# Constant table loaded in two parts, routing signal split in two, and the closing norm pipelined by token tile

A Trainium2 kernel in raw Bass, reviewed for correctness before it was run.

## The reference

~~~python
import math
import jax, jax.numpy as jnp
from jax import lax
import numpy as np
D_MODEL = 1024
BATCH = 1
SEQ = 256
DEPTH = 2
DEC_BATCH = 8
DEC_SEQ = 1
PAST_LEN = 2048
PAGE_SIZE = 128
N_RET_LAYERS = (DEPTH + 1) // 2
N_HG_LAYERS = DEPTH // 2
RET_HEADS = 4
RET_DK = D_MODEL // RET_HEADS
RET_DV = 2 * D_MODEL // RET_HEADS
RET_QK = RET_HEADS * RET_DK
RET_V = RET_HEADS * RET_DV
HG_EXPAND = 128
HG_HEADS = D_MODEL // HG_EXPAND
HG_DK = HG_EXPAND
HG_DV = D_MODEL // HG_HEADS
HG_W = HG_HEADS * HG_DK
D_FF = 2816
N_EXPERTS = 8
TOP_K = 2
D_FF_EXPERT = 3584
CHUNK = 64
ROPE_THETA = 10000.0
NORM_EPS = 1e-6
GN_EPS = 1e-5
kernel_name = "retnet_hgrn2_hybrid_moe_step"
F32 = jnp.float32
def rmsnorm(x, g, eps=NORM_EPS):
    xf = x.astype(F32)
    y = xf * lax.rsqrt(jnp.mean(xf * xf, axis=-1, keepdims=True) + eps)
    return (y * g.astype(F32)).astype(x.dtype)
def rotary(x, pos):
    half = x.shape[-1] // 2
    inv = jnp.power(ROPE_THETA, -jnp.arange(half, dtype=F32) / half)
    ang = pos[:, None] * inv[None, :]
    cos = jnp.cos(ang)[None, :, None, :]
    sin = jnp.sin(ang)[None, :, None, :]
    x1, x2 = x[..., :half], x[..., half:]
    return jnp.concatenate([x1 * cos - x2 * sin, x2 * cos + x1 * sin], axis=-1)
def to_chunks(a, c):
    b, l = a.shape[0], a.shape[1]
    return jnp.moveaxis(a.reshape(b, l // c, c, *a.shape[2:]), 1, 0)
def from_chunks(a):
    a = jnp.moveaxis(a, 0, 1)
    return a.reshape(a.shape[0], a.shape[1] * a.shape[2], *a.shape[3:])
def retention_scan(q, k, v, s0):
    l, h = q.shape[1], q.shape[2]
    c = math.gcd(l, CHUNK)
    log_gamma = jnp.log1p(-jnp.exp2(-5.0 - jnp.arange(h, dtype=F32)))
    t = jnp.arange(c, dtype=F32)
    rel = t[:, None] - t[None, :]
    causal = rel >= 0
    decay_mask = jnp.where(causal[None], jnp.exp(jnp.where(causal, rel, 0.0)[None] * log_gamma[:, None, None]), 0.0)
    decay_in = jnp.exp((t + 1.0)[:, None] * log_gamma[None, :])
    decay_out = jnp.exp((c - 1.0 - t)[:, None] * log_gamma[None, :])
    decay_chunk = jnp.exp(c * log_gamma)
    def step(s, xs):
        qc, kc, vc = xs
        scores = jnp.einsum('bthd,bshd->bhts', qc, kc) * decay_mask[None]
        o = jnp.einsum('bhts,bshe->bthe', scores, vc) + jnp.einsum('bthd,bhde->bthe', qc * decay_in[None, :, :, None], s)
        s_new = s * decay_chunk[None, :, None, None] + jnp.einsum('bshd,bshe->bhde', kc * decay_out[None, :, :, None], vc)
        return s_new, o
    s_fin, o = lax.scan(step, s0, (to_chunks(q, c), to_chunks(k, c), to_chunks(v, c)))
    return from_chunks(o), s_fin
def hgrn_scan(q, k, logf, i, s0):
    l = q.shape[1]
    c = math.gcd(l, CHUNK)
    tri = jnp.tril(jnp.ones((c, c), dtype=bool))
    def step(s, xs):
        qc, kc, gc, ic = xs
        b = jnp.cumsum(gc, axis=1)
        diff = b[:, :, None] - b[:, None, :]
        w = jnp.exp(jnp.where(tri[None, :, :, None, None], diff, -jnp.inf))
        a = jnp.einsum('bthd,btshd->bhts', qc, w * kc[:, None])
        o = jnp.einsum('bhts,bshe->bthe', a, ic) + jnp.einsum('bthd,bhde->bthe', qc * jnp.exp(b), s)
        b_last = b[:, -1]
        s_new = s * jnp.exp(b_last)[..., None] + jnp.einsum('bshd,bshe->bhde', kc * jnp.exp(b_last[:, None] - b), ic)
        return s_new, o
    xs = (to_chunks(q, c), to_chunks(k, c), to_chunks(logf, c), to_chunks(i, c))
    s_fin, o = lax.scan(step, s0, xs)
    return from_chunks(o), s_fin
def retention_mixer(h, w_in, gn_g, w_out, s0, pos):
    bsz, l, _ = h.shape
    proj = h @ w_in
    q, k, v, g = jnp.split(proj, [RET_QK, 2 * RET_QK, 2 * RET_QK + RET_V], axis=-1)
    q = rotary(q.reshape(bsz, l, RET_HEADS, RET_DK).astype(F32), pos)
    k = rotary(k.reshape(bsz, l, RET_HEADS, RET_DK).astype(F32), pos) * (RET_DK ** -0.5)
    v = v.reshape(bsz, l, RET_HEADS, RET_DV).astype(F32)
    o, s = retention_scan(q, k, v, s0.astype(F32))
    mu = jnp.mean(o, axis=-1, keepdims=True)
    var = jnp.mean(jnp.square(o - mu), axis=-1, keepdims=True)
    on = (o - mu) * lax.rsqrt(var + GN_EPS) * gn_g.astype(F32).reshape(RET_HEADS, RET_DV)
    o = (jax.nn.silu(g.astype(F32)) * on.reshape(bsz, l, RET_V)).astype(h.dtype)
    return o @ w_out, s
def hgrn_mixer(h, w_in, lb, norm_g, w_out, s0):
    bsz, l, _ = h.shape
    proj = h @ w_in
    q, f, i, g = jnp.split(proj, 4, axis=-1)
    q = jax.nn.silu(q.astype(F32)).reshape(bsz, l, HG_HEADS, HG_DK)
    forget = lb[None, None, :] + (1.0 - lb[None, None, :]) * jax.nn.sigmoid(f.astype(F32))
    k = (1.0 - forget).reshape(bsz, l, HG_HEADS, HG_DK)
    logf = jnp.log(forget).reshape(bsz, l, HG_HEADS, HG_DK)
    i = i.astype(F32).reshape(bsz, l, HG_HEADS, HG_DV)
    o, s = hgrn_scan(q, k, logf, i, s0.astype(F32))
    on = o * lax.rsqrt(jnp.mean(o * o, axis=-1, keepdims=True) + NORM_EPS) * norm_g.astype(F32).reshape(HG_HEADS, HG_DV)
    o = (jax.nn.silu(g.astype(F32)) * on.reshape(bsz, l, HG_HEADS * HG_DV)).astype(h.dtype)
    return o @ w_out, s
def swiglu(h, wg, wu, wd):
    return (jax.nn.silu(h @ wg) * (h @ wu)) @ wd
def moe_swiglu(h, router, wg, wu, wd):
    probs = jax.nn.softmax((h @ router).astype(F32), axis=-1)
    vals, idx = lax.top_k(probs, TOP_K)
    vals = vals / jnp.sum(vals, axis=-1, keepdims=True)
    combine = jnp.sum(jax.nn.one_hot(idx, N_EXPERTS, dtype=F32) * vals[..., None], axis=-2)
    out = jnp.zeros(h.shape, F32)
    for e in range(N_EXPERTS):
        out = out + combine[..., e:e + 1] * swiglu(h, wg[e], wu[e], wd[e]).astype(F32)
    return out.astype(h.dtype)
def trunk(x, ret_states, hg_states, pos, state_dtype,
          norm_mix_g, norm_ffn_g, final_norm_g, ret_w_in, ret_gn_g, ret_w_out,
          hg_w_in, hg_lb_param, hg_norm_g, hg_w_out, ffn_w_gate, ffn_w_up, ffn_w_down,
          moe_router, moe_w_gate, moe_w_up, moe_w_down):
    p = jax.nn.softmax(hg_lb_param.astype(F32), axis=0)
    lbs = jnp.cumsum(p, axis=0) - p[0:1]
    new_ret, new_hg = [], []
    for layer in range(DEPTH):
        j = layer // 2
        h = rmsnorm(x, norm_mix_g[layer])
        if layer % 2 == 0:
            out, s = retention_mixer(h, ret_w_in[j], ret_gn_g[j], ret_w_out[j], ret_states[j], pos)
            new_ret.append(s.astype(state_dtype))
        else:
            out, s = hgrn_mixer(h, hg_w_in[j], lbs[layer], hg_norm_g[j], hg_w_out[j], hg_states[j])
            new_hg.append(s.astype(state_dtype))
        x = x + out
        h = rmsnorm(x, norm_ffn_g[layer])
        if layer % 2 == 0:
            x = x + swiglu(h, ffn_w_gate[j], ffn_w_up[j], ffn_w_down[j])
        else:
            x = x + moe_swiglu(h, moe_router[j], moe_w_gate[j], moe_w_up[j], moe_w_down[j])
    return rmsnorm(x, final_norm_g), jnp.stack(new_ret), jnp.stack(new_hg)
def setup_inputs(seed: int = 0) -> dict:
    key = jax.random.key(seed)
    ks = jax.random.split(key, 24)
    nrm = lambda k, shape, s: jax.random.normal(k, shape, F32) * s
    d = D_MODEL
    return {
        "x_prompt": nrm(ks[0], (BATCH, SEQ, d), 1.0),
        "x_sample": nrm(ks[1], (DEC_BATCH, DEC_SEQ, d), 1.0),
        "state_retention": nrm(ks[2], (N_RET_LAYERS, DEC_BATCH, RET_HEADS, RET_DK, RET_DV), 0.1),
        "state_hgrn": nrm(ks[3], (N_HG_LAYERS, DEC_BATCH, HG_HEADS, HG_DK, HG_DV), 0.5),
        "norm_mix_g": 1.0 + nrm(ks[4], (DEPTH, d), 0.02),
        "norm_ffn_g": 1.0 + nrm(ks[5], (DEPTH, d), 0.02),
        "final_norm_g": 1.0 + nrm(ks[6], (d,), 0.02),
        "ret_w_in": nrm(ks[7], (N_RET_LAYERS, d, 2 * RET_QK + 2 * RET_V), d ** -0.5),
        "ret_gn_g": 1.0 + nrm(ks[8], (N_RET_LAYERS, RET_V), 0.02),
        "ret_w_out": nrm(ks[9], (N_RET_LAYERS, RET_V, d), RET_V ** -0.5),
        "hg_w_in": nrm(ks[10], (N_HG_LAYERS, d, 4 * HG_W), d ** -0.5),
        "hg_lb_param": 1.0 + nrm(ks[11], (DEPTH, HG_W), 0.1),
        "hg_norm_g": 1.0 + nrm(ks[12], (N_HG_LAYERS, HG_HEADS * HG_DV), 0.02),
        "hg_w_out": nrm(ks[13], (N_HG_LAYERS, HG_HEADS * HG_DV, d), (HG_HEADS * HG_DV) ** -0.5),
        "ffn_w_gate": nrm(ks[14], (N_RET_LAYERS, d, D_FF), d ** -0.5),
        "ffn_w_up": nrm(ks[15], (N_RET_LAYERS, d, D_FF), d ** -0.5),
        "ffn_w_down": nrm(ks[16], (N_RET_LAYERS, D_FF, d), D_FF ** -0.5),
        "moe_router": nrm(ks[17], (N_HG_LAYERS, d, N_EXPERTS), d ** -0.5),
        "moe_w_gate": nrm(ks[18], (N_HG_LAYERS, N_EXPERTS, d, D_FF_EXPERT), d ** -0.5),
        "moe_w_up": nrm(ks[19], (N_HG_LAYERS, N_EXPERTS, d, D_FF_EXPERT), d ** -0.5),
        "moe_w_down": nrm(ks[20], (N_HG_LAYERS, N_EXPERTS, D_FF_EXPERT, d), D_FF_EXPERT ** -0.5),
    }
def reference(x_prompt, x_sample, state_retention, state_hgrn, norm_mix_g, norm_ffn_g, final_norm_g,
              ret_w_in, ret_gn_g, ret_w_out, hg_w_in, hg_lb_param, hg_norm_g, hg_w_out,
              ffn_w_gate, ffn_w_up, ffn_w_down, moe_router, moe_w_gate, moe_w_up, moe_w_down):
    weights = (norm_mix_g, norm_ffn_g, final_norm_g, ret_w_in, ret_gn_g, ret_w_out,
               hg_w_in, hg_lb_param, hg_norm_g, hg_w_out, ffn_w_gate, ffn_w_up, ffn_w_down,
               moe_router, moe_w_gate, moe_w_up, moe_w_down)
    bp, lp = x_prompt.shape[0], x_prompt.shape[1]
    ls = x_sample.shape[1]
    ret0 = jnp.zeros((N_RET_LAYERS, bp, RET_HEADS, RET_DK, RET_DV), F32)
    hg0 = jnp.zeros((N_HG_LAYERS, bp, HG_HEADS, HG_DK, HG_DV), F32)
    pos_p = jnp.arange(lp, dtype=F32)
    y_prompt, ret_p, hg_p = trunk(x_prompt, ret0, hg0, pos_p, x_prompt.dtype, *weights)
    pos_s = PAST_LEN + jnp.arange(ls, dtype=F32)
    y_sample, ret_s, hg_s = trunk(x_sample, state_retention, state_hgrn, pos_s, state_retention.dtype, *weights)
    return (y_prompt, y_sample, ret_p, ret_s, hg_p, hg_s)
_drawn_inputs = setup_inputs
def setup_inputs(seed=0):
    import zlib
    import numpy as np
    out = dict(_drawn_inputs(seed))
    spreads = {}
    factors = {}
    for name, (base, spread) in spreads.items():
        noise = np.random.default_rng([zlib.crc32(name.encode()), seed]).standard_normal(out[name].shape)
        drawn = base * np.exp(spread * noise) if base else spread * noise
        out[name] = __import__('jax').numpy.asarray(drawn.astype(out[name].dtype))
    for name, factor in factors.items():
        out[name] = (out[name] * factor).astype(out[name].dtype)
    return out
~~~

## The kernel before

This version passed the check below.

Parts that the change does not touch are left out, as marked.

~~~python
from contextlib import ExitStack
import numpy as np
import concourse.bass as bass
from concourse import mybir
ALU = mybir.AluOpType
ACT = mybir.ActivationFunctionType
F32 = mybir.dt.float32
F32R = mybir.dt.float32r
I32 = mybir.dt.int32
U32 = mybir.dt.uint32
AX = mybir.AxisListType
P = 128
D = 1024
KD = D // P
NP_ = 256
NS = 8
NT = NP_ + NS
PAST = 2048
RH, RDK, RDV = 4, 256, 512
HH = 8
FF = 2816
FT = FF // P
NE, FE = 8, 3584
C = 96
ROUNDS = -(-NT // C)
CHUNK = 64
NEPS, GEPS = 1e-6, 1e-5
PIECE = 4096
RING = 7
DRING = 5
EP = 3 * (FE // 512)
FPL = 4
WPL = 3
UNITS = 4
CONST = {}
_at = 0
for _n, _w in (("cos", NT), ("sin", NT), ("dmask", RH * 256), ("dout", 2 * RH), ("ident", P), ("mean_d", P),
               ("mean_gn", P), ("ones", P), ("col_gn", 64), ("col_hg", 64), ("rowsel", 8 * P),
               ("ltri", P), ("slot", C), ("exp8", 8), ("valid", 3), ("reset", NP_), ("lvl", 7 * P), ("eps", 2)):
    CONST[_n] = (_at, _at + _w)
    _at += _w
NCONST = _at
def constants():
    c = np.zeros((P, NCONST), np.float32)
    def put(name, v):
        a, b = CONST[name]
        c[:v.shape[0], a:b] = v.reshape(v.shape[0], -1)
    f = np.float32
    half = RDK // 2
    inv = np.power(f(10000.0), -np.arange(half, dtype=f) / f(half)).astype(f)
    pos = np.concatenate([np.arange(NP_), PAST + np.zeros(NS)]).astype(f)
    ang = (pos[None, :] * inv[:, None]).astype(f)
    put("cos", np.cos(ang))
    put("sin", np.sin(ang))
    lg = np.log1p(-np.exp2(-5.0 - np.arange(RH)))
    s, t = np.arange(P)[:, None], np.arange(P)[None, :]
    scale = RDK ** -0.5
    dm = np.zeros((P, RH, 2, P))
    for h in range(RH):
        dm[:, h, 0] = np.where(t >= s, np.exp(np.maximum(t - s, 0) * lg[h]), 0.0) * scale
        dm[:, h, 1] = np.exp((t + P - s) * lg[h]) * scale
    put("dmask", dm.astype(f))
    do = np.zeros((P, 2, RH))
    for st in range(2):
        for h in range(RH):
# ... lines 66 to 88 left out
GAMMA = [float(np.float32(1.0 - 2.0 ** (-5 - h))) for h in range(RH)]
VEC = {"mix": 0, "ffn": 16, "gn": 32, "hgn": 48, "lb": 56}
NVEC = 72
RWI_ORDER = (0, 2, 4, 5, 1, 3, 6, 7, 8, 9, 10, 11)
QK_TILES = [[4 * g + i for i in range(4)] + [8 + 4 * g + i for i in range(4)] for g in range(2)]
# ... lines 94 to 180 left out
def hybrid_step(nc, ins, outs):
    FILL, BANKS = fills()
    with ExitStack() as ctx:
        def sb(name, shape, dt=F32, scope=ctx):
            return scope.enter_context(nc.sbuf_tensor(name, shape, dt))
        def sem(name):
            return ctx.enter_context(nc.semaphore(name))
# ... lines 188 to 209 left out
        ps = ctx.enter_context(nc.psum_tensor("ps", [P, 8, 512], F32))
        def piece(s):
            return ring[:, s * PIECE:(s + 1) * PIECE]
        def cc(name):
            a, b = CONST[name]
            return cst[:, a:b]
# ... lines 216 to 290 left out
        RB = 10800
# ... lines 292 to 301 left out
        r1 = part(earena, RB + 288, 3, 8)
        reff = part(earena, RB + 312, 3, ROUNDS * 8 + 8)
        wab = part(earena, RB + 440, 3, 4)
        va = part(earena, RB + 452, 2, 3)
        vt = part(earena, RB + 458, 2, 3)
        rowf = part(earena, RB + 464, 2, 3)
        rowi = earena[:, RB + 470:RB + 476].bitcast(U32).rearrange("p (a b) -> p a b", a=2)
        nrf = part(earena, RB + 476, 4)
        nri = earena[:, RB + 480:RB + 481].bitcast(I32)
        red3 = part(earena, RB + 484, 3)
        fsum = part(earena, RB + 488, 3)
        frs = part(earena, RB + 492, 3)
        ya = part(ring, 0, 3, D)
        yb = part(ring, 3072, 3, D)
        yf = part(ring, 6144, 3, D)
        ysq = part(ring, 9216, D)
        v_scr = nc.dram_tensor("v_scr", (NS, 2048), F32)
        i_scr = nc.dram_tensor("i_scr", (NS, D), F32)
        y_scr = nc.dram_tensor("y_scr", (ROUNDS * NE * C, D), F32)
        s_x = sem("tokens_loaded")
        s_c = sem("constants_loaded")
        s_v = sem("vectors_loaded")
        bank_full = [sem(f"bank_full{b}") for b in range(8)]
        bank_free = [sem(f"bank_free{b}") for b in range(8)]
        arrived = [sem(f"piece_arrived{s}") for s in range(DRING)]
        moe_arrived = [sem(f"expert_piece_arrived{s}") for s in range(RING)]
        piece_used = sem("piece_used")
        lb_in = sem("bound_shifted")
        lb_exp = sem("bound_exponentials")
        squares = sem("squares")
        h_ready = sem("h_ready")
# ... lines 333 to 339 left out
        hid_hi_ok = sem("hidden_high")
        hid_ok = sem("hidden_low")
        fw_hi_ok = sem("swiglu_weights_high")
        fw_lo_ok = sem("swiglu_weights_low")
        fw_used = sem("swiglu_weights_used")
        sq_summed = sem("squares_summed")
        pad_ok = sem("pad_rows_cleared")
        e_in = sem("softmax_shifted")
        fin_in = sem("combined")
        fin_mean = sem("final_mean")
        v_stored = sem("v_stored")
        s_store = [sem(f"ret_state_stored{j}") for j in range(2)]
        unit_s = [sem(f"unit_state_in{j}") for j in range(UNITS)]
        unit_v = [sem(f"unit_v_in{j}") for j in range(UNITS)]
        unit_new = sem("unit_updated")
        unit_pe = sem("unit_multiplied")
        unit_out = [sem(f"unit_stored{j}") for j in range(UNITS)]
        sq_ok = sem("o_squares")
        r8_ok = sem("row_rstd_ready")
# ... lines 359 to 365 left out
        hs_store = sem("hgrn_state_stored")
        hu_in = [sem(f"hunit_state_in{j}") for j in range(2)]
        hu_i = [sem(f"hunit_i_in{j}") for j in range(2)]
        hu_new = sem("hunit_updated")
        hu_pe = sem("hunit_multiplied")
        hu_out = [sem(f"hunit_stored{j}") for j in range(2)]
        rt_in = sem("router_loaded")
        e_ok = sem("softmax_exp")
        mask_ok = sem("choice_ready")
        route_ok = sem("routing_ready")
        sel_ok = sem("selection_ready")
        xg_full = sem("gathered")
        xe_ok = sem("expert_x_ready")
        gate_ok = sem("expert_silu_ready")
        hide_ok = sem("expert_hidden_ready")
        hide_hi_ok = sem("expert_hidden_high")
        hide_lo_ok = sem("expert_hidden_low")
        w_hi_ok = sem("down_weights_high")
        w_lo_ok = sem("down_weights_low")
        w_used = sem("down_weights_used")
        y_free = sem("expert_y_copied")
        y_store = sem("expert_y_stored")
        zero_ok = sem("zeros_ready")
        zero_stored = sem("zeros_stored")
        all_stored = sem("all_y_stored")
        ya_in = sem("rows_gathered")
        fin_sq = sem("final_squares")
        fin_std = sem("final_std")
        fin_ok = sem("final_ready")
        out_done = sem("outputs_stored")
        def bank(name, parts=P):
            return ps[0:parts, FILL[name][0], :]
        def filled(eng, name):
            b, k = FILL[name]
            eng.wait_ge(bank_full[b], k + 1)
        def frees(ins, name):
            ins.then_inc(bank_free[FILL[name][0]], 1)
        def freed(eng, name):
            b, k = FILL[name]
            eng.wait_ge(bank_free[b], k + 1)
        rwi = ins["ret_w_in"][0].rearrange("(k p) n -> p k n", p=P)
        rwo = ins["ret_w_out"][0].rearrange("(k p) n -> p k n", p=P)
        fwg = ins["ffn_w_gate"][0].rearrange("(k p) n -> p k n", p=P)
        fwu = ins["ffn_w_up"][0].rearrange("(k p) n -> p k n", p=P)
        fwd = ins["ffn_w_down"][0].rearrange("(k p) n -> p k n", p=P)
        hwi = ins["hg_w_in"][0].rearrange("(k p) n -> p k n", p=P)
        hwo = ins["hg_w_out"][0].rearrange("(k p) n -> p k n", p=P)
        dense = []
        for j in RWI_ORDER:
# ... lines 415 to 423 left out
        HG_ORDER = (1, 2, 0, 3)
# ... lines 425 to 430 left out
        NDENSE = len(dense)
# ... lines 432 to 454 left out
        NB = len(blocks)
# ... lines 456 to 468 left out
        NCH = FE // 512
# ... lines 470 to 482 left out
        def moe_dest(kind, t):
# ... lines 484 to 486 left out
            return v.rearrange("p (e k n) -> p e k n", e=1, k=8)
        ret_in = ins["state_retention"][0].rearrange("b h (k p) e -> b h p k e", p=P)
        ret_out = outs["ret_s"][0].rearrange("b h (k p) e -> b h p k e", p=P)
        ret_pout = outs["ret_p"][0, 0].rearrange("h (k p) e -> h p k e", p=P)
        hg_in = ins["state_hgrn"][0].rearrange("b h d e -> b d h e")
        hg_out = outs["hg_s"][0].rearrange("b h d e -> b d h e")
        hg_pout = outs["hg_p"][0, 0].rearrange("h d e -> d h e")
# ... lines 494 to 498 left out
        def _(sp):
            sp.wait_ge(s_x, 32)
            sp.wait_ge(s_c, 16)
            for n, (name, loads) in enumerate(dense):
                if n >= DRING:
                    filled(sp, last_tile[dense[n - DRING][0]])
                for src, k, w, off in loads:
                    dst = piece(n % DRING)[:, off:off + k * w].rearrange("p (k n) -> p k n", k=k)
                    sp.dma_start(dst, src).then_inc(arrived[n % DRING], 16)
            def reused(e, t):
                prev = t - RING
                if prev < 0:
                    e, prev = e - 1, prev + EP
                kind, c = epieces[prev]
                if kind == "d":
                    sp.wait_ge(w_lo_ok, e * (4 * NCH) + 4 * (c + 1))
                else:
                    sp.wait_ge(piece_used, e * (2 * NCH) + (2 * c + (kind == "u") + 1))
            for t, (kind, c) in enumerate(epieces):
                if t < DRING:
                    filled(sp, last_tile[dense[NDENSE - DRING + t][0]])
                elif t < RING:
                    filled(sp, ("hrs", 7))
                    sp.wait_ge(hs_store, 16)
                    freed(sp, ("kt", 3))
                    for j in range(2):
                        sp.wait_ge(hu_out[j], 16 * (NS // 2))
                else:
                    reused(0, t)
                sp.dma_start(moe_dest(kind, t), moe_source(0, kind, c)).then_inc(moe_arrived[t % RING], 16)
            def expert(e, i):
                for t, (kind, c) in enumerate(epieces):
                    reused(i, t)
                    sp.dma_start(moe_dest(kind, t), moe_source(e, kind, c)).then_inc(moe_arrived[t % RING], 16)
            with sp.Fori(1, NE) as e:
                expert(e, e)
            sp.wait_ge(route_ok, 1)
            rounds = sp.value_load(nri[0:1, 0:1], min_val=1, max_val=ROUNDS)
            with sp.If(rounds > 1):
# ... lines 538 to 541 left out
        def _(pool):
# ... lines 543 to 610 left out
            G = nc.gpsimd
            for b in range(NS):
                S = hunit[b % 2][:, 0, :].rearrange("p (h e) -> p h e", h=8)
                I = hunit[b % 2][:, 1, :].rearrange("p (h e) -> p h e", h=8)
                pool.wait_ge(hu_in[b % 2], 16 * (b // 2 + 1))
                G.tensor_tensor(S, S, fsmp[:, :, b:b + 1].to_broadcast([P, 8, P]), ALU.mult)
                pool.wait_ge(hu_i[b % 2], 16 * (b // 2 + 1))
                link(G.tensor_tensor(I, I, hk[:, :, NP_ + b:NP_ + b + 1].to_broadcast([P, 8, P]), ALU.mult))
                G.tensor_tensor(S, S, I, ALU.add).then_inc(hu_new, 1)
                pool.wait_ge(hu_new, b + 1)
                pool.dma_start(hg_out[b], hunit[b % 2][:, 0, :].rearrange("p (h e) -> p h e", h=8))\
                    .then_inc(hu_out[b % 2], 16)
                if b + 2 < NS:
                    load_i(b + 2)
                    load_h(b + 2)
            pool.wait_ge(all_stored, 1)
            for w, dst in enumerate((ya, yb)):
                for t in range(3):
                    m = P if t < 2 else NS
                    pool.indirect_dma_start(dst[0:m, t, :], None, y_scr[:, :],
                                            bass.IndirectOffsetOnAxis(ap=rowi[0:m, w, t:t + 1], axis=0))\
                        .then_inc(ya_in, 16)
        @block.scalar
        def _(act):
            A = nc.scalar
            steps = [0]
            def link(i):
                steps[0] += 1
                i.then_inc(act_step, 1)
                act.wait_ge(act_step, steps[0])
            act.dma_start(x_in[:, 0:2, :], ins["x_prompt"][0].rearrange("(t p) d -> p t d", p=P)).then_inc(s_x, 16)
            act.dma_start(x_in[0:NS, 2, :], ins["x_sample"].rearrange("b s d -> (b s) d")).then_inc(s_x, 16)
            act.dma_start(cst[:, :], ins["consts"]).then_inc(s_c, 16)
            for src, r, n in ((ins["norm_mix_g"].rearrange("l (k p) -> (l k) p", p=P), VEC["mix"], 16),
                              (ins["norm_ffn_g"].rearrange("l (k p) -> (l k) p", p=P), VEC["ffn"], 16),
                              (ins["ret_gn_g"].rearrange("l (k p) -> (l k) p", p=P), VEC["gn"], 16),
                              (ins["hg_norm_g"].rearrange("l (k p) -> (l k) p", p=P), VEC["hgn"], 8),
                              (ins["hg_lb_param"].rearrange("l (k p) -> (l k) p", p=P), VEC["lb"], 16)):
                act.dma_start(vrow[r:r + n, :], src).then_inc(s_v, 16)
            def norm(n):
                for hf_ in range(2):
                    if n:
# ... lines 653 to 659 left out
                filled(act, ("ms", n))
                frees(A.activation(std[:, :], bank(("ms", n))[:, 0:NT], ACT.Sqrt, bias=eps_n), ("ms", n))
            act.wait_ge(s_c, 16)
            act.wait_ge(lb_in, 1)
            A.activation(lbt[:, 1:3, :], lbt[:, 1:3, :], ACT.Exp).then_inc(lb_exp, 1)
            norm(0)
            for g in range(2):
                for i in range(8 * g, 8 * g + 8):
                    filled(act, ("v", i))
                    if i % 8 >= 2:
                        filled(act, ("vtr", i - 2))
                    elif g:
                        filled(act, ("st", 1, 1))
                    frees(A.copy(tmpT[:, i % 2, :], bank(("v", i))[:, 0:NT]), ("v", i))
                for h in (2 * g, 2 * g + 1):
                    filled(act, ("kdt", h))
                    if h >= 1:
                        filled(act, ("st", h - 1, 1))
                    for st in range(2):
                        i = A.activation(kdec[:, st, :], bank(("kdt", h))[:, 256 * st:256 * st + 256], ACT.Copy,
                                         scale=dout[:, st, h:h + 1])
                    frees(i, ("kdt", h))
                    for j in range(2):
                        filled(act, ("o", h, j))
                        if h == 2 and j == 0:
                            act.wait_ge(v_stored, 32)
                        frees(A.copy(oT[:, 4 * h + 2 * j:4 * h + 2 * j + 2, 0:NP_],
                                     bank(("o", h, j)).rearrange("p (a t) -> p a t", a=2)), ("o", h, j))
                    for j in range(2):
# ... lines 689 to 740 left out
            act.wait_ge(f_ok, 8)
            A.activation(hf[:, :, 0:NP_], hf[:, :, 0:NP_], ACT.Ln).then_inc(logf_ok, 1)
            for i in range(8):
                filled(act, ("hi", i))
# ... lines 745 to 781 left out
            act.wait_ge(h_ready, 32)
            act.dma_start(w_rt, ins["moe_router"][0].rearrange("(k p) e -> p k e", p=P)).then_inc(rt_in, 16)
            act.dma_start(gfin, ins["final_norm_g"].partition_broadcast(P)).then_inc(rt_in, 16)
            for j in range(12):
                filled(act, ("tok", j))
# ... lines 787 to 793 left out
            A.activation(prb, prb, ACT.Exp).then_inc(e_ok, 1)
            act.wait_ge(route_ok, 1)
            rounds = act.value_load(nri[0:1, 0:1], min_val=1, max_val=ROUNDS)
            act.sem_inc(y_free, 1)
            with act.Fori(0, rounds) as r:
                with act.Fori(0, NE) as e:
                    i = r * NE + e
                    for c in range(NCH + 1):
                        if c < NCH:
                            act.wait_ge(piece_used, i * (2 * NCH) + (2 * c + 1))
                            act.wait_ge(hide_ok, i * NCH + (1 + max(c - 1, 0)))
                            A.activation(act_g[:, c % 2, :], ps[:, c % 2, 0:4 * C], ACT.Silu).then_inc(gate_ok, 1)
                        if c:
# ... lines 807 to 812 left out
                        if c < NCH:
                            act.wait_ge(hide_ok, i * NCH + (c + 2))
                            if c == 0:
                                act.wait_ge(w_used, i * (4 * NCH) + 2)
# ... lines 817 to 819 left out
                    A.copy(y_out[0:C, 512:1024], ps[0:C, 5, :]).then_inc(y_free, 1)
                    act.wait_ge(y_free, i + 2)
                    act.dma_start(y_scr[bass.ds(i * C, C), :], y_out[0:C, :]).then_inc(y_store, 16)
                    act.wait_ge(y_store, i * 16 + 16)
            A.copy(frs[:, 0:1], red3[:, 0:1]).then_inc(all_stored, 1)
            for t in range(3):
                m = P if t < 2 else NS
                act.wait_ge(fin_in, t + 1)
                A.activation(ysq[0:m, :], yf[0:m, t, :], ACT.Square, accum_out=fsum[0:m, t:t + 1]).then_inc(fin_sq, 1)
                act.wait_ge(fin_mean, t + 1)
                A.activation(fsum[0:m, t:t + 1], fsum[0:m, t:t + 1], ACT.Sqrt).then_inc(fin_std, 1)
            for t in range(3):
                act.wait_ge(fin_ok, t + 1)
                if t < 2:
                    act.dma_start(outs["y_p"][0, P * t:P * t + P, :], yf[:, t, :]).then_inc(out_done, 16)
                else:
                    act.dma_start(outs["y_s"].rearrange("b s d -> (b s) d"), yf[0:NS, 2, :]).then_inc(out_done, 16)
            act.wait_ge(out_done, 48)
            for s_ in range(2):
                act.wait_ge(s_store[s_], 32)
# ... lines 840 to 843 left out
        def _(dve):
            V = nc.vector
            steps = [0]
            def link(i):
                steps[0] += 1
                i.then_inc(dve_step, 1)
                dve.wait_ge(dve_step, steps[0])
            dve.wait_ge(s_c, 16)
            for j in range(4):
                filled(dve, ("xt", j))
# ... lines 854 to 866 left out
            link(V.tensor_tensor(lbt[:, 3, :], lbt[:, 1, :], lbt[:, 2, :], ALU.add))
            link(V.reciprocal(lbt[:, 4, :], lbt[:, 3, :]))
            link(V.tensor_tensor(lbt[:, 1, :], lbt[:, 1, :], lbt[:, 4, :], ALU.mult))
            link(V.tensor_tensor(lbt[:, 2, :], lbt[:, 2, :], lbt[:, 4, :], ALU.mult))
# ... lines 871 to 874 left out
            def norm(n, gain):
                freed(dve, ("ms", n))
                link(V.reciprocal(rstd[:, :], std[:, :]))
                filled(dve, ("ms", n))
                for k in range(KD):
                    V.scalar_tensor_tensor(out=hT[:, k, :], in0=xT[:, k, :], scalar=vec[:, gain + k:gain + k + 1],
                                           in1=rstd[:, :], op0=ALU.mult, op1=ALU.mult).then_inc(h_ready, 1)
            def residual(kind):
                for i in range(8):
                    filled(dve, (kind, i))
                    frees(V.tensor_tensor(xT[:, i, :], xT[:, i, :], bank((kind, i))[:, 0:NT], ALU.add), (kind, i))
                freed(dve, (kind, 7))
            norm(0, VEC["mix"])
            def rotate(a):
                dst = qT if a < 4 else kT
                t = 2 * (a % 4)
                filled(dve, ("qk", 2 * a))
                filled(dve, ("qk", 2 * a + 1))
                x1, x2 = bank(("qk", 2 * a))[:, 0:NT], bank(("qk", 2 * a + 1))[:, 0:NT]
                if rotated[0]:
                    dve.wait_ge(qk_ready, rotated[0])
                V.tensor_tensor(rot[:, 0, :], x1, cos, ALU.mult)
                V.tensor_tensor(rot[:, 1, :], x2, sin, ALU.mult)
                frees(V.tensor_tensor(rot[:, 2, :], x2, cos, ALU.mult), ("qk", 2 * a + 1))
                frees(V.tensor_tensor(rot[:, 3, :], x1, sin, ALU.mult), ("qk", 2 * a))
                freed(dve, ("qk", 2 * a))
                V.tensor_tensor(dst[:, t, :], rot[:, 0, :], rot[:, 1, :], ALU.subtract)
                V.tensor_tensor(dst[:, t + 1, :], rot[:, 2, :], rot[:, 3, :], ALU.add).then_inc(qk_ready, 1)
                rotated[0] += 1
            def v_rows(i):
# ... lines 905 to 908 left out
            def update(u):
                b, h = unit_of(u)
                j = u % UNITS
                S = unit[:, j, 0:1024]
# ... lines 913 to 957 left out
            freed(dve, ("var", 0))
            V.reciprocal(rstd[0:8, :], std[0:8, :]).then_inc(r8_ok, 1)
            for h in range(RH):
                filled(dve, ("rs", h))
# ... lines 962 to 1020 left out
            T = [bch[:, :, c, CHUNK - 1] for c in range(4)]
# ... lines 1022 to 1026 left out
            def exponents(l):
                if l >= 2:
                    filled(dve, reader(l - 2))
                L = lev[l % 2]
# ... lines 1031 to 1055 left out
            def operands(l):
                dve.wait_ge(lev_exp, l + 1)
                L = lev[l % 2]
# ... lines 1059 to 1065 left out
                else:
                    L = L.rearrange("p (h t) -> p h t", h=8)
# ... lines 1068 to 1106 left out
            freed(dve, ("hvar", 0))
            V.reciprocal(rstd[0:8, :], std[0:8, :]).then_inc(r8_ok, 1)
            for h in range(HH):
                filled(dve, ("hrs", h))
# ... lines 1111 to 1129 left out
            link(V.reduce_sum(red3, prb, AX.X))
            link(V.reciprocal(fsum, red3))
            link(V.tensor_tensor(prb, prb, fsum.unsqueeze(2).to_broadcast([P, 3, 8]), ALU.mult))
            for t in range(3):
                link(V.max(m8[:, t, :], prb[:, t, :]))
                i = V.max_index(ix[:, t, :], m8[:, t, :], prb[:, t, :])
            link(i)
            link(V.tensor_copy(ixf, ix))
            valid = cc("valid")
            for t in range(3):
                V.tensor_scalar(oa[:, t, :], cc("exp8"), ixf[:, t, 0:1], valid[:, t:t + 1], ALU.is_equal, ALU.mult)
                i = V.tensor_scalar(ob[:, t, :], cc("exp8"), ixf[:, t, 1:2], valid[:, t:t + 1], ALU.is_equal, ALU.mult)
            link(i)
            V.tensor_tensor(mm_, oa, ob, ALU.add).then_inc(mask_ok, 1)
            link(V.tensor_tensor(wab[:, :, 2], m8[:, :, 0], m8[:, :, 1], ALU.add))
            link(V.reciprocal(wab[:, :, 3], wab[:, :, 2]))
            V.tensor_tensor(wab[:, :, 0], m8[:, :, 0], wab[:, :, 3], ALU.mult)
            V.tensor_tensor(wab[:, :, 1], m8[:, :, 1], wab[:, :, 3], ALU.mult)
            filled(dve, ("rk", 0))
            frees(V.tensor_copy(rk, bank(("rk", 0))[:, 0:32].rearrange("p (a e) -> p a e", a=4)), ("rk", 0))
            freed(dve, ("rk", 0))
            dve.wait_ge(mask_ok, 1)
            link(V.memset(reff, -1.0))
            for r in range(ROUNDS):
                link(V.tensor_scalar(r1, rk[:, 0:3, :], 1.0 - r * C, None, ALU.add))
                link(V.tensor_tensor(r1, r1, mm_, ALU.mult))
                link(V.tensor_scalar(reff[:, :, 8 * r:8 * r + 8], r1, -1.0, None, ALU.add))
            link(V.reduce_max(nrf[:, 0:1], rk[:, 3, :], AX.X))
            link(V.memset(nrf[:, 1:2], 1.0))
            for r in range(1, ROUNDS):
                link(V.tensor_scalar(nrf[:, 2:3], nrf[:, 0:1], float(r * C), None, ALU.is_gt))
                link(V.tensor_tensor(nrf[:, 1:2], nrf[:, 1:2], nrf[:, 2:3], ALU.add))
            link(V.tensor_copy(nri, nrf[:, 1:2]))
            for w, o in enumerate((oa, ob)):
                link(V.tensor_tensor(r1, rk[:, 0:3, :], o, ALU.mult))
                link(V.reduce_sum(va[:, w, :], r1, AX.X))
                link(V.tensor_scalar(rowf[:, w, :], ixf[:, :, w], float(C), None, ALU.mult))
                link(V.tensor_tensor(rowf[:, w, :], rowf[:, w, :], va[:, w, :], ALU.add))
                for r in range(1, ROUNDS):
                    link(V.tensor_scalar(vt[:, w, :], va[:, w, :], float(r * C), float((NE - 1) * C), ALU.is_ge,
                                         ALU.mult))
                    link(V.tensor_tensor(rowf[:, w, :], rowf[:, w, :], vt[:, w, :], ALU.add))
            V.tensor_copy(rowi, rowf).then_inc(route_ok, 1)
            def select(i):
                for t in range(3):
                    s = V.tensor_scalar(gsel[:, t, :], cc("slot"), reff[:, t, bass.ds(i, 1)], None, ALU.is_equal)
                s.then_inc(sel_ok, 1)
            dve.sem_inc(hide_ok, 1)
            select(0)
            dve.wait_ge(route_ok, 1)
            rounds = dve.value_load(nri[0:1, 0:1], min_val=1, max_val=ROUNDS)
            with dve.Fori(0, rounds) as r:
                with dve.Fori(0, NE) as e:
                    i = r * NE + e
                    dve.wait_ge(xg_full, i + 1)
                    for q in range(2):
                        V.tensor_copy(xe[:, 4 * q:4 * q + 4, :],
                                      ps[:, 6 + q, 0:4 * C].rearrange("p (a s) -> p a s", a=4)).then_inc(xe_ok, 1)
                    select(i + 1)
                    def low_parts(c, js):
                        for j in js:
# ... lines 1191 to 1193 left out
                    for c in range(NCH + 1):
                        if c:
                            low_parts(c - 1, (0, 1))
                        if c < NCH:
                            dve.wait_ge(piece_used, i * (2 * NCH) + (2 * c + 2))
                            dve.wait_ge(gate_ok, i * NCH + (c + 1))
                            V.tensor_tensor(hide[:, c % 2, :], act_g[:, c % 2, :], ps[:, 2 + c % 2, 0:4 * C], ALU.mult)\
                                .then_inc(hide_ok, 1)
                        if c:
                            low_parts(c - 1, (2, 3))
                        if c < NCH:
                            dve.wait_ge(hide_hi_ok, i * NCH + (c + 1))
                            V.tensor_tensor(hide_lo[:, c % 2, :], hide[:, c % 2, :],
                                            hide_hi[:, c % 2, :].bitcast(F32), ALU.subtract).then_inc(hide_lo_ok, 1)
            dve.wait_ge(ya_in, 96)
            for t in range(3):
                m = P if t < 2 else NS
                link(V.scalar_tensor_tensor(out=yf[0:m, t, :], in0=ya[0:m, t, :], scalar=wab[0:m, t, 0:1],
                                            in1=x_tok[0:m, t, :], op0=ALU.mult, op1=ALU.add))
                V.scalar_tensor_tensor(out=yf[0:m, t, :], in0=yb[0:m, t, :], scalar=wab[0:m, t, 1:2],
                                       in1=yf[0:m, t, :], op0=ALU.mult, op1=ALU.add).then_inc(fin_in, 1)
                dve.wait_ge(fin_sq, t + 1)
                V.tensor_scalar(fsum[0:m, t:t + 1], fsum[0:m, t:t + 1], 1.0 / D, NEPS, ALU.mult, ALU.add)\
                    .then_inc(fin_mean, 1)
                dve.wait_ge(fin_std, t + 1)
                link(V.reciprocal(frs[0:m, t:t + 1], fsum[0:m, t:t + 1]))
                V.scalar_tensor_tensor(out=yf[0:m, t, :], in0=yf[0:m, t, :], scalar=frs[0:m, t:t + 1],
                                       in1=gfin[0:m, :], op0=ALU.mult, op1=ALU.mult).then_inc(fin_ok, 1)
        @block.tensor
        def _(pe):
            def claim(name):
                b, k = FILL[name]
                if k:
                    pe.wait_ge(bank_free[b], k)
            def close(ins, name):
                ins.then_inc(bank_full[FILL[name][0]], 1)
            def mm(out, lhsT, rhs, first=True, last=True):
                return nc.tensor.matmul(out, lhsT, rhs, start=first, stop=last)
            pe.wait_ge(s_c, 16)
            pe.wait_ge(s_x, 32)
            for j in range(4):
                claim(("xt", j))
                for a in range(4):
                    k = 4 * (j % 2) + a
                    i = nc.tensor.transpose(bank(("xt", j))[:, P * a:P * a + P], x_in[:, j // 2, P * k:P * k + P], ident)
                close(i, ("xt", j))
            for k in range(KD):
                i = nc.tensor.transpose(bank(("xt", 4))[:, NS * k:NS * k + NS], x_in[0:NS, 2, P * k:P * k + P],
                                        ident[0:NS, 0:NS])
            close(i, ("xt", 4))
            pe.wait_ge(s_v, 80)
# ... lines 1245 to 1252 left out
            def arrive(name):
                pe.wait_ge(arrived[where[name]], need[name])
            def project(name, w, n_norm=None):
                claim(name)
                for k in range(KD):
# ... lines 1258 to 1260 left out
                close(i, name)
            def pview(name, k, off=0, n=None):
                w = (n or PIECE // k) * k
                return piece(where[name])[:, off:off + w].rearrange("p (k n) -> p k n", k=k)
            def to_tokens(kind, src, dst):
                freed(pe, src)
                claim(dst)
# ... lines 1268 to 1316 left out
            LAG = 3
# ... lines 1318 to 1348 left out
                p_ = ("rwi", 8 + i // 4)
                if i % 4 == 0:
                    arrive(p_)
                project(("g", i), pview(p_, 8)[:, :, P * (i % 4):P * (i % 4) + P])
                if i >= LAG:
                    sample_unit(16 + i - LAG)
            for u in range(32 - LAG, 32):
                sample_unit(u)
            freed(pe, ("so", 1))
            for h in range(RH):
                freed(pe, ("o", h, 0))
                freed(pe, ("o", h, 1))
                claim(("mu", h))
                for e in range(4):
                    i = mm(bank(("mu", h))[:, 0:NT], cc("mean_gn"), oT[:, 4 * h + e, :], e == 0, e == 3)
                close(i, ("mu", h))
            claim(("var", 0))
            for h in range(RH):
                pe.wait_ge(sq_ok, h + 1)
                for e in range(4):
                    i = mm(bank(("var", 0), 8)[:, 0:NT], col_gn[:, h, :], sqg[:, e, :], h + e == 0, h + e == 6)
                if h < 3:
                    i.then_inc(sq_summed, 1)
            close(i, ("var", 0))
            pe.wait_ge(r8_ok, 1)
            for h in range(RH):
                claim(("rs", h))
                close(mm(bank(("rs", h))[:, 0:NT], rowsel[0:8, h, :], rstd[0:8, :]), ("rs", h))
            for j in range(4):
                p_ = ("rwo", j)
# ... lines 1379 to 1428 left out
            for l in range(8):
                if l:
                    pe.wait_ge(lev_x, l)
                for j in range(4):
                    name = ("lv", l, j)
                    claim(name)
                    for a in range(4):
                        h, t = 2 * j + a // 2, a % 2
                        if l:
                            L = lev[(l - 1) % 2].rearrange("p (h t) -> p h t", h=8)
# ... lines 1439 to 1456 left out
            L = lev[1].rearrange("p (h t) -> p h t", h=8)
# ... lines 1458 to 1464 left out
            L = lev[0].rearrange("p (n t) -> p n t", t=P)
# ... lines 1466 to 1485 left out
            for j in range(4):
# ... lines 1487 to 1494 left out
                close(i, ("ho", j))
            pe.wait_ge(sq_ok, RH + 1)
            claim(("hvar", 0))
            for h in range(HH):
# ... lines 1499 to 1501 left out
            for h in range(HH):
                claim(("hrs", h))
                close(mm(bank(("hrs", h))[:, 0:NT], rowsel[0:8, h, :], rstd[0:8, :]), ("hrs", h))
            pe.wait_ge(o_ok, RH + 1)
            for i_ in range(8):
                p_ = ("hwo", i_ // 4)
# ... lines 1508 to 1540 left out
            freed(pe, ("rk", 0))
            pe.wait_ge(route_ok, 1)
            rounds = pe.value_load(nri[0:1, 0:1], min_val=1, max_val=ROUNDS)
            pe.sem_inc(w_used, 2)
            with pe.Fori(0, rounds) as r:
                with pe.Fori(0, NE) as e:
# ... lines 1547 to 1550 left out
                    def up(c):
                        pe.wait_ge(hide_ok, n * NCH + (1 + max(c - 1, 0)))
                        for z, kind in enumerate("gu"):
                            expert_arrived(kind, c)
# ... lines 1555 to 1560 left out
                    def down(c):
# ... lines 1562 to 1564 left out
                        for j in range(4):
# ... lines 1566 to 1576 left out
                            i.then_inc(w_used, 1)
                    pe.wait_ge(sel_ok, n + 1)
                    for k in range(KD):
                        for t in range(3):
# ... lines 1581 to 1589 left out
INPUTS = ["x_prompt", "x_sample", "state_retention", "state_hgrn", "norm_mix_g", "norm_ffn_g", "final_norm_g",
          "ret_w_in", "ret_gn_g", "ret_w_out", "hg_w_in", "hg_lb_param", "hg_norm_g", "hg_w_out", "ffn_w_gate",
          "ffn_w_up", "ffn_w_down", "moe_router", "moe_w_gate", "moe_w_up", "moe_w_down"]
OUTPUTS = [("y_p", (1, NP_, D)), ("y_s", (NS, 1, D)), ("ret_p", (1, 1, RH, RDK, RDV)),
           ("ret_s", (1, NS, RH, RDK, RDV)), ("hg_p", (1, 1, HH, P, P)), ("hg_s", (1, NS, HH, P, P))]
def kernel(**inputs):
# ... lines 1596 to 1600 left out
    ins = {n: nc.dram_tensor("in_" + n, a.shape, mybir.dt.from_np(a.dtype), kind="ExternalInput").ap()
           for n, a in arrays.items()}
    outs = {n: nc.dram_tensor("out_" + n, s, F32, kind="ExternalOutput").ap() for n, s in OUTPUTS}
# ... lines 1604 to 1607 left out
~~~

## The change

The change shortens the start and the tail of the step. The identity, mean matrix and eps columns move to the front of the constant table and load alone, and the rest follows behind the first weight piece under its own semaphore. The expert loop may start once the round count and the first selection exist, while the output row numbers are computed behind that under `rows_ok`. At the end the gathers are ordered and counted per token tile, the mean and eps are folded into the ScalarE square root, and VectorE normalises tile t-1 after combining tile t.

~~~diff
--- before.py
+++ after.py
@@ -33,14 +33,15 @@
 WPL = 3
 UNITS = 4
 CONST = {}
 _at = 0
-for _n, _w in (("cos", NT), ("sin", NT), ("dmask", RH * 256), ("dout", 2 * RH), ("ident", P), ("mean_d", P),
-               ("mean_gn", P), ("ones", P), ("col_gn", 64), ("col_hg", 64), ("rowsel", 8 * P),
-               ("ltri", P), ("slot", C), ("exp8", 8), ("valid", 3), ("reset", NP_), ("lvl", 7 * P), ("eps", 2)):
+for _n, _w in (("ident", P), ("mean_d", P), ("eps", 2),
+               ("cos", NT), ("sin", NT), ("dmask", RH * 256), ("dout", 2 * RH), ("mean_gn", P), ("ones", P), ("col_gn", 64), ("col_hg", 64), ("rowsel", 8 * P),
+               ("ltri", P), ("slot", C), ("exp8", 8), ("valid", 3), ("reset", NP_), ("lvl", 7 * P)):
     CONST[_n] = (_at, _at + _w)
     _at += _w
 NCONST = _at
+FIRST = CONST["cos"][0]
 def constants():
     c = np.zeros((P, NCONST), np.float32)
     def put(name, v):
         a, b = CONST[name]
@@ -319,8 +320,9 @@
         i_scr = nc.dram_tensor("i_scr", (NS, D), F32)
         y_scr = nc.dram_tensor("y_scr", (ROUNDS * NE * C, D), F32)
         s_x = sem("tokens_loaded")
         s_c = sem("constants_loaded")
+        s_c2 = sem("further_constants_loaded")
         s_v = sem("vectors_loaded")
         bank_full = [sem(f"bank_full{b}") for b in range(8)]
         bank_free = [sem(f"bank_free{b}") for b in range(8)]
         arrived = [sem(f"piece_arrived{s}") for s in range(DRING)]
@@ -345,9 +347,8 @@
         sq_summed = sem("squares_summed")
         pad_ok = sem("pad_rows_cleared")
         e_in = sem("softmax_shifted")
         fin_in = sem("combined")
-        fin_mean = sem("final_mean")
         v_stored = sem("v_stored")
         s_store = [sem(f"ret_state_stored{j}") for j in range(2)]
         unit_s = [sem(f"unit_state_in{j}") for j in range(UNITS)]
         unit_v = [sem(f"unit_v_in{j}") for j in range(UNITS)]
@@ -371,9 +372,10 @@
         hu_out = [sem(f"hunit_stored{j}") for j in range(2)]
         rt_in = sem("router_loaded")
         e_ok = sem("softmax_exp")
         mask_ok = sem("choice_ready")
-        route_ok = sem("routing_ready")
+        route_ok = sem("rounds_ready")
+        rows_ok = sem("output_rows_ready")
         sel_ok = sem("selection_ready")
         xg_full = sem("gathered")
         xe_ok = sem("expert_x_ready")
         gate_ok = sem("expert_silu_ready")
@@ -387,9 +389,9 @@
         y_store = sem("expert_y_stored")
         zero_ok = sem("zeros_ready")
         zero_stored = sem("zeros_stored")
         all_stored = sem("all_y_stored")
-        ya_in = sem("rows_gathered")
+        ya_in = [sem(f"rows_gathered{t}") for t in range(3)]
         fin_sq = sem("final_squares")
         fin_std = sem("final_std")
         fin_ok = sem("final_ready")
         out_done = sem("outputs_stored")
@@ -504,8 +506,10 @@
                     filled(sp, last_tile[dense[n - DRING][0]])
                 for src, k, w, off in loads:
                     dst = piece(n % DRING)[:, off:off + k * w].rearrange("p (k n) -> p k n", k=k)
                     sp.dma_start(dst, src).then_inc(arrived[n % DRING], 16)
+                if n == 0:
+                    sp.dma_start(cst[:, FIRST:], ins["consts"][:, FIRST:]).then_inc(s_c2, 16)
             def reused(e, t):
                 prev = t - RING
                 if prev < 0:
                     e, prev = e - 1, prev + EP
@@ -623,14 +627,15 @@
                 if b + 2 < NS:
                     load_i(b + 2)
                     load_h(b + 2)
             pool.wait_ge(all_stored, 1)
-            for w, dst in enumerate((ya, yb)):
-                for t in range(3):
-                    m = P if t < 2 else NS
+            pool.wait_ge(rows_ok, 1)
+            for t in range(3):
+                m = P if t < 2 else NS
+                for w, dst in enumerate((ya, yb)):
                     pool.indirect_dma_start(dst[0:m, t, :], None, y_scr[:, :],
                                             bass.IndirectOffsetOnAxis(ap=rowi[0:m, w, t:t + 1], axis=0))\
-                        .then_inc(ya_in, 16)
+                        .then_inc(ya_in[t], 16)
         @block.scalar
         def _(act):
             A = nc.scalar
             steps = [0]
@@ -639,9 +644,9 @@
                 i.then_inc(act_step, 1)
                 act.wait_ge(act_step, steps[0])
             act.dma_start(x_in[:, 0:2, :], ins["x_prompt"][0].rearrange("(t p) d -> p t d", p=P)).then_inc(s_x, 16)
             act.dma_start(x_in[0:NS, 2, :], ins["x_sample"].rearrange("b s d -> (b s) d")).then_inc(s_x, 16)
-            act.dma_start(cst[:, :], ins["consts"]).then_inc(s_c, 16)
+            act.dma_start(cst[:, 0:FIRST], ins["consts"][:, 0:FIRST]).then_inc(s_c, 16)
             for src, r, n in ((ins["norm_mix_g"].rearrange("l (k p) -> (l k) p", p=P), VEC["mix"], 16),
                               (ins["norm_ffn_g"].rearrange("l (k p) -> (l k) p", p=P), VEC["ffn"], 16),
                               (ins["ret_gn_g"].rearrange("l (k p) -> (l k) p", p=P), VEC["gn"], 16),
                               (ins["hg_norm_g"].rearrange("l (k p) -> (l k) p", p=P), VEC["hgn"], 8),
@@ -671,8 +676,10 @@
                     elif g:
                         filled(act, ("st", 1, 1))
                     frees(A.copy(tmpT[:, i % 2, :], bank(("v", i))[:, 0:NT]), ("v", i))
                 for h in (2 * g, 2 * g + 1):
+                    if h == 0:
+                        act.wait_ge(s_c2, 16)
                     filled(act, ("kdt", h))
                     if h >= 1:
                         filled(act, ("st", h - 1, 1))
                     for st in range(2):
@@ -825,10 +832,11 @@
             for t in range(3):
                 m = P if t < 2 else NS
                 act.wait_ge(fin_in, t + 1)
                 A.activation(ysq[0:m, :], yf[0:m, t, :], ACT.Square, accum_out=fsum[0:m, t:t + 1]).then_inc(fin_sq, 1)
-                act.wait_ge(fin_mean, t + 1)
-                A.activation(fsum[0:m, t:t + 1], fsum[0:m, t:t + 1], ACT.Sqrt).then_inc(fin_std, 1)
+                act.wait_ge(fin_sq, t + 1)
+                A.activation(fsum[0:m, t:t + 1], fsum[0:m, t:t + 1], ACT.Sqrt, bias=eps_n[0:m], scale=1.0 / D)\
+                    .then_inc(fin_std, 1)
             for t in range(3):
                 act.wait_ge(fin_ok, t + 1)
                 if t < 2:
                     act.dma_start(outs["y_p"][0, P * t:P * t + P, :], yf[:, t, :]).then_inc(out_done, 16)
@@ -884,8 +892,9 @@
                     filled(dve, (kind, i))
                     frees(V.tensor_tensor(xT[:, i, :], xT[:, i, :], bank((kind, i))[:, 0:NT], ALU.add), (kind, i))
                 freed(dve, (kind, 7))
             norm(0, VEC["mix"])
+            dve.wait_ge(s_c2, 16)
             def rotate(a):
                 dst = qT if a < 4 else kT
                 t = 2 * (a % 4)
                 filled(dve, ("qk", 2 * a))
@@ -1147,8 +1156,12 @@
             V.tensor_tensor(wab[:, :, 1], m8[:, :, 1], wab[:, :, 3], ALU.mult)
             filled(dve, ("rk", 0))
             frees(V.tensor_copy(rk, bank(("rk", 0))[:, 0:32].rearrange("p (a e) -> p a e", a=4)), ("rk", 0))
             freed(dve, ("rk", 0))
+            def select(i):
+                for t in range(3):
+                    s = V.tensor_scalar(gsel[:, t, :], cc("slot"), reff[:, t, bass.ds(i, 1)], None, ALU.is_equal)
+                s.then_inc(sel_ok, 1)
             dve.wait_ge(mask_ok, 1)
             link(V.memset(reff, -1.0))
             for r in range(ROUNDS):
                 link(V.tensor_scalar(r1, rk[:, 0:3, :], 1.0 - r * C, None, ALU.add))
@@ -1158,9 +1171,11 @@
             link(V.memset(nrf[:, 1:2], 1.0))
             for r in range(1, ROUNDS):
                 link(V.tensor_scalar(nrf[:, 2:3], nrf[:, 0:1], float(r * C), None, ALU.is_gt))
                 link(V.tensor_tensor(nrf[:, 1:2], nrf[:, 1:2], nrf[:, 2:3], ALU.add))
-            link(V.tensor_copy(nri, nrf[:, 1:2]))
+            V.tensor_copy(nri, nrf[:, 1:2]).then_inc(route_ok, 1)
+            dve.sem_inc(hide_ok, 1)
+            select(0)
             for w, o in enumerate((oa, ob)):
                 link(V.tensor_tensor(r1, rk[:, 0:3, :], o, ALU.mult))
                 link(V.reduce_sum(va[:, w, :], r1, AX.X))
                 link(V.tensor_scalar(rowf[:, w, :], ixf[:, :, w], float(C), None, ALU.mult))
@@ -1168,15 +1183,9 @@
                 for r in range(1, ROUNDS):
                     link(V.tensor_scalar(vt[:, w, :], va[:, w, :], float(r * C), float((NE - 1) * C), ALU.is_ge,
                                          ALU.mult))
                     link(V.tensor_tensor(rowf[:, w, :], rowf[:, w, :], vt[:, w, :], ALU.add))
-            V.tensor_copy(rowi, rowf).then_inc(route_ok, 1)
-            def select(i):
-                for t in range(3):
-                    s = V.tensor_scalar(gsel[:, t, :], cc("slot"), reff[:, t, bass.ds(i, 1)], None, ALU.is_equal)
-                s.then_inc(sel_ok, 1)
-            dve.sem_inc(hide_ok, 1)
-            select(0)
+            V.tensor_copy(rowi, rowf).then_inc(rows_ok, 1)
             dve.wait_ge(route_ok, 1)
             rounds = dve.value_load(nri[0:1, 0:1], min_val=1, max_val=ROUNDS)
             with dve.Fori(0, rounds) as r:
                 with dve.Fori(0, NE) as e:
@@ -1204,22 +1213,23 @@
                         if c < NCH:
                             dve.wait_ge(hide_hi_ok, i * NCH + (c + 1))
                             V.tensor_tensor(hide_lo[:, c % 2, :], hide[:, c % 2, :],
                                             hide_hi[:, c % 2, :].bitcast(F32), ALU.subtract).then_inc(hide_lo_ok, 1)
-            dve.wait_ge(ya_in, 96)
-            for t in range(3):
-                m = P if t < 2 else NS
-                link(V.scalar_tensor_tensor(out=yf[0:m, t, :], in0=ya[0:m, t, :], scalar=wab[0:m, t, 0:1],
-                                            in1=x_tok[0:m, t, :], op0=ALU.mult, op1=ALU.add))
-                V.scalar_tensor_tensor(out=yf[0:m, t, :], in0=yb[0:m, t, :], scalar=wab[0:m, t, 1:2],
-                                       in1=yf[0:m, t, :], op0=ALU.mult, op1=ALU.add).then_inc(fin_in, 1)
-                dve.wait_ge(fin_sq, t + 1)
-                V.tensor_scalar(fsum[0:m, t:t + 1], fsum[0:m, t:t + 1], 1.0 / D, NEPS, ALU.mult, ALU.add)\
-                    .then_inc(fin_mean, 1)
-                dve.wait_ge(fin_std, t + 1)
-                link(V.reciprocal(frs[0:m, t:t + 1], fsum[0:m, t:t + 1]))
-                V.scalar_tensor_tensor(out=yf[0:m, t, :], in0=yf[0:m, t, :], scalar=frs[0:m, t:t + 1],
-                                       in1=gfin[0:m, :], op0=ALU.mult, op1=ALU.mult).then_inc(fin_ok, 1)
+            for t in range(4):
+                if t < 3:
+                    m = P if t < 2 else NS
+                    dve.wait_ge(ya_in[t], 32)
+                    link(V.scalar_tensor_tensor(out=yf[0:m, t, :], in0=ya[0:m, t, :], scalar=wab[0:m, t, 0:1],
+                                                in1=x_tok[0:m, t, :], op0=ALU.mult, op1=ALU.add))
+                    V.scalar_tensor_tensor(out=yf[0:m, t, :], in0=yb[0:m, t, :], scalar=wab[0:m, t, 1:2],
+                                           in1=yf[0:m, t, :], op0=ALU.mult, op1=ALU.add).then_inc(fin_in, 1)
+                if t:
+                    z = t - 1
+                    m = P if z < 2 else NS
+                    dve.wait_ge(fin_std, z + 1)
+                    link(V.reciprocal(frs[0:m, z:z + 1], fsum[0:m, z:z + 1]))
+                    V.scalar_tensor_tensor(out=yf[0:m, z, :], in0=yf[0:m, z, :], scalar=frs[0:m, z:z + 1],
+                                           in1=gfin[0:m, :], op0=ALU.mult, op1=ALU.mult).then_inc(fin_ok, 1)
         @block.tensor
         def _(pe):
             def claim(name):
                 b, k = FILL[name]
@@ -1354,8 +1364,9 @@
                     sample_unit(16 + i - LAG)
             for u in range(32 - LAG, 32):
                 sample_unit(u)
             freed(pe, ("so", 1))
+            pe.wait_ge(s_c2, 16)
             for h in range(RH):
                 freed(pe, ("o", h, 0))
                 freed(pe, ("o", h, 1))
                 claim(("mu", h))
~~~

## The check

The check is the build for the chip, then a run in the instruction-level simulator with its race detector on. The run must end, and the outputs must be finite and agree with the reference within bounds. The ways it can end:

A. it passes
B. a data race: two accesses to the same memory (SBUF, PSUM or DRAM) that nothing orders, a PSUM bank conflict among them
C. a semaphore race: a wait that different increments can meet, or an increment or clear that is not ordered with a wait and can change what the wait sees
D. deadlock or hang: instructions wait on each other for ever, whether the build finds the cycle, the simulator stops, or the run times out
E. NaN or inf turns up in an output or on the way
F. wrong values: finite, but they differ from the reference by more than the check allows
G. a read of memory that was never written or still holds another tile's data, or an access out of bounds
H. the build refuses the kernel: no space, an operand or instruction that the hardware rules do not allow, or a check of the builder such as low-precision accumulation
I. the chip stops the program with an error

## The review, before the run

**Constant split.** `FIRST` is 128+128+2 = 258. The two DMAs cover columns 0:258 and 258:NCONST, which are disjoint and complete. Data is placed through `put` and read through `cc`, both by name, so the reordering alone moves nothing wrongly in the code shown.

- Readers that hold only `s_c` use `ident` (the `xt` transposes), `mean_d` (the norm) and `eps_n`. All three lie in the first part.
- VectorE waits `s_c2` before defining `rotate`, so `cos`, `sin` and every later mask are covered.
- ScalarE waits `s_c2` at `h == 0`, before its first use of `dout`.
- TensorE waits `s_c2` before `mean_gn`. Anything it does after `qk_ready` is also ordered behind VectorE's wait.
- GpSimd has no new wait, and its early code is not shown. The visible GpSimd arithmetic reads `fsmp` and `hk` and uses no constants. This is a small remaining doubt.
- No cycle arises. The sync queue waits `s_x` and `s_c`, both fed by ScalarE's queue, and issues the second part straight after piece 0. That part depends on no consumer.

**Earlier `route_ok`.** It now fires on the copy into `nri`, whose source `nrf[:, 1:2]` was linked. Each engine still waits for it before `value_load`.

`select(0)` reads `reff`, whose writes are all linked, and it keeps its single `sel_ok` increment. `hide_ok` is still seeded once. In the loop, `select(i + 1)` waits for `xg_full` before overwriting `gsel`.

TensorE can now gather while VectorE computes rows, which makes overlap the question.

- The gather writes PSUM banks 6 and 7, and the row code touches no PSUM. The `rk` bank was freed earlier.
- ScalarE's first expert write needs `piece_used`. That needs `xe_ok`, which comes after the row code in VectorE program order.
- `gsel` is now written before `oa`, `ob`, `ixf` and `rk` have their last reads, so sharing memory with them would corrupt rows. `gsel` is 3·96 = 288 floats, and the space before `r1` at `RB + 288` is also 288.
- That space is also filled by the routing tiles: 64 for `w_rt`, 32 for `rk` and several tiles of 24. `gsel` therefore most likely sits below `RB` with the expert buffers. The declaration is hidden, so this place deserves the least trust.
- `reff` holds 32 columns per tile and the largest index is 24.

**Rows.** `rowi` is signalled by `rows_ok`. GpSimd waits for both `all_stored` and `rows_ok` before using it as the gather index. VectorE never rewrites `rowi`.

**Gathers.** Each `ya_in[t]` receives two DMAs of 16, and VectorE waits for 32, so a partial count cannot pass. Tile t+1 may still be landing while tile t is read, in disjoint columns of `ya` and `yb`.

**Closing norm.** VectorE posts `fin_in` t+1 after `yf[t]`, and ScalarE squares it and posts `fin_sq`. ScalarE waits for its own `fin_sq` before the in-place `Sqrt` on `fsum`, which closes its read-after-write.

VectorE waits `fin_std` z+1 before reading `fsum[z]` and rewriting `yf[z]`. The square that read `yf[z]` is finished by then.

Order on VectorE is combine 0, combine 1, finish 0, combine 2, finish 1, finish 2. ScalarE's compute loop waits only on `fin_in` and itself, so there is no deadlock. `fin_sq`, `fin_std` and `fin_ok` each end at 3, and every increment comes in order from one engine.

`frs[:, 0:1]`, written by ScalarE with `all_stored`, is ordered before VectorE's reciprocal through the gather.

**Numerics.** The Trainium skill's "ScalarE: Activation LUTs" gives func(scale·in + bias), so sqrt(sum/1024 + eps) equals the old two-step form. `eps_n[0:m]` is a per-partition operand that matches 128 or 8 rows. It is in the first part of the table, and ScalarE has waited for it.

**Resources.** The change adds a net three semaphores. No SBUF is added.

Chances: A 89%, B 3%, C 1%, D 1%, E 1%, F 2%, G 1%, H 2%, I 0%.
Forecast: A

## The result

The version passed the check.

## Why

The version passed in the simulator with the race detector on. No run with a part left out is shown, so the small slips below are not run.

**Constants in two parts.** `FIRST` is 128 + 128 + 2 = 258. `cst[:, 0:FIRST]` and `cst[:, FIRST:]` therefore meet without overlap. Several lines of the start are left out, so that it needs no more than `ident`, `mean_d` and `eps` under `s_c` rests partly on the pass.

VectorE's `dve.wait_ge(s_c2, 16)` stands before `rotate` reads the tables. ScalarE's wait stands before `dout` scales the first `kdt`, and TensorE's before `mean_gn`. ScalarE's wait orders its read of `dout` after the second DMA directly. Whether `filled(act, ("kdt", h))` would already order it through VectorE's wait depends on lines that are left out. The second DMA is issued right after piece 0, before any `filled` wait of the sync queue, so it depends on no consumer.

**The early `route_ok`.** It is attached to `V.tensor_copy(nri, nrf[:, 1:2])`, the copy that produces the value. Every engine shown to load `nri` waits for it first.

The copy is no longer linked, but VectorE keeps `dve.wait_ge(route_ok, 1)` before its own `value_load`. `select(0)` reads `reff`, whose writes all went through `link`.

**The split-off rows.** `rowi` is now finished after the expert loop may have started. In the lines shown only GpSimd's gathers read it, and `pool.wait_ge(rows_ok, 1)` stands before them. Without that line, the gathers would follow the row numbers only through `all_stored` and VectorE's program order, a chain that was not tried alone. The explicit wait makes the order direct.

**Overlap of selection and rows.** TensorE may gather into banks 6 and 7 while VectorE does the row arithmetic, which touches no PSUM. `gsel` is written before the last reads of `oa`, `ob`, `ixf` and `rk`. The correct outputs show that this write did no harm in the run. The addresses themselves are not shown.

**Gather counts.** Each `ya_in[t]` gets two increments of 16, one from `ya` and one from `yb`, and the wait is for 32. A single shared semaphore with waits of 32, 64 and 96 would have been a fault. Parts of a later tile's gathers could make up the count for an earlier one.

**The closing norm.** ScalarE writes `fsum[t]` through `accum_out` and then reads it as the input of `Sqrt`. `act.wait_ge(fin_sq, t + 1)` stands between the two. Before the change VectorE sat between them, so dropping `fin_mean` without this wait would have left a same-engine read after write open.

VectorE rewrites `yf[z]` only after `fin_std` reaches z + 1. That follows the square's read of the same tile.

VectorE's order is combine 0, combine 1, finish 0, combine 2, finish 1, finish 2. ScalarE's loop waits on `fin_in` and on its own `fin_sq`, so no cycle exists. The scale `1.0 / D` and the bias `eps_n[0:m]` give the same sqrt(sum/1024 + eps) as the two former steps.

**Not settled.** The number of rounds that the run took is not shown. A second or third round depends on the inputs, although `reff` has 32 columns and the highest index is 24. GpSimd's early code is left out, so that it reads no constant too early rests on the pass and not on a line.

## On a chip

The simulator pass does not show the chip's timing. The same-engine hazard that the skill's VectorE page measures, including a ScalarE accumulator read by the next instruction, is met in the closing norm by the `fin_sq` wait on ScalarE and by `link` on VectorE. No chip run is shown.

## The review in hindsight

The review forecast A and was right. The deciding step was to go through each moved signal and name its remaining readers: `route_ok` for `nri`, `rows_ok` for `rowi`, `s_c2` for the later constants.

Its other strong step was counting `ya_in[t]` as two DMAs of 16 per semaphore. This ruled out a partial count standing in for a full one. It also saw that ScalarE's wait on its own `fin_sq` closes the read after write on `fsum`, though it did not name the round trip through VectorE that closed it in the old code.

It placed its least trust in `gsel` against the routing tiles. The reordering does change lifetimes there and the addresses cannot be read. Its estimate that `gsel` "most likely sits below `RB`" is still not confirmed by any printed line; the pass shows only that no harm was done.

It did not say that the number of rounds in the checked run is unknown, although it bounded the largest index correctly.

## What to carry to other kernels

When one load or one signal is split in two, list every reader of the old one and find the wait that now covers it, on each engine separately. When work is moved ahead of a signal's former place, check which buffers are now written before the last read of any buffer that may share their memory. When another engine is taken out of a chain, look for the same-engine read after write that its semaphores used to close. Give each group of DMAs in flight its own semaphore and wait for its full count.
